# A change to a kernel

A Trainium2 kernel in raw Bass. Each change is traced through the code before it is run; then its result is given, and at the end why.

## The inputs

From the reference program:

~~~python
D_MODEL = 1024
BATCH = 1
SEQ = 256
DEPTH = 1
N_MIXERS = 4
MIX_WIDTH = D_MODEL // 4
HEAD_DIM = 64
N_HEADS = MIX_WIDTH // HEAD_DIM
CHUNK = 64
ROPE_THETA = 10000.0
NORM_EPS = 1e-6
NEG_INF = -1e30
CONV_W = 4
NSA_KV_GROUPS = 2
NSA_HPG = N_HEADS // NSA_KV_GROUPS
KV_WIDTH = NSA_KV_GROUPS * HEAD_DIM
CMP_LEN = 32
CMP_STRIDE = 16
SEL_BLOCK = 64
SEL_TOPK = 16
WINDOW = 512
WIN_QBLOCK = 128
SEL_QBLOCK = 32
FORCE_BONUS = 1e3
PEER_HEADS = 8
PEER_NKEYS = 128
PEER_EXPERTS = PEER_NKEYS * PEER_NKEYS
PEER_QDIM = 256
PEER_TOPK = 16
PEER_TCHUNK = 128
IN_WIDTHS = (
    MIX_WIDTH, MIX_WIDTH, MIX_WIDTH, MIX_WIDTH,
    MIX_WIDTH, MIX_WIDTH, MIX_WIDTH, N_HEADS, N_HEADS, MIX_WIDTH,
    MIX_WIDTH, KV_WIDTH, KV_WIDTH, KV_WIDTH, KV_WIDTH, KV_WIDTH, KV_WIDTH, 3 * N_HEADS,
    MIX_WIDTH, MIX_WIDTH, MIX_WIDTH, MIX_WIDTH,
)
IN_OFFSETS = tuple(int(v) for v in np.cumsum(IN_WIDTHS)[:-1])
N_IN = sum(IN_WIDTHS)
~~~

The reference program's inputs, by name, type and shape:

~~~text
x: float32 [1, 256, 1024]
norm1_g: float32 [1, 1024]
w_in: float32 [1, 1024, 4116]
hgrn_lb: float32 [1, 256]
hgrn_onorm_g: float32 [1, 256]
mlstm_conv_w: float32 [1, 4, 512]
mlstm_conv_b: float32 [1, 512]
mlstm_gate_b: float32 [1, 8]
mlstm_onorm_g: float32 [1, 256]
nsa_qnorm_g: float32 [1, 64]
nsa_knorm_g: float32 [1, 3, 64]
nsa_cmp_pe: float32 [1, 2, 32, 64]
nsa_cmp_w: float32 [1, 2, 2048, 64]
ret_onorm_g: float32 [1, 256]
w_up: float32 [1, 4, 256, 1024]
w_gate: float32 [1, 4, 1024, 1024]
w_out: float32 [1, 1024, 1024]
norm2_g: float32 [1, 1024]
peer_wq: float32 [1, 1024, 2048]
peer_keys: float32 [1, 8, 2, 128, 128]
peer_u: float32 [1, 16384, 1024]
peer_v: float32 [1, 16384, 1024]
~~~

## The kernel

This version passes the check below. Parts that the changes do not touch are left out, as marked.

~~~python
from contextlib import ExitStack
import concourse.bass as bass
from concourse import mybir
F32 = mybir.dt.float32
BF16 = mybir.dt.bfloat16
U32 = mybir.dt.uint32
ALU = mybir.AluOpType
ACT = mybir.ActivationFunctionType
AX = mybir.AxisListType.X
P = 128
T = 256
NT = T // P
D = 1024
KD = D // P
H = 4
HD = 64
NCMP = 15
CMPL = 32
CMPS = 16
CMPR = 3 * 16 + NCMP
PH = 8
PK = 16
NK = 128
EPS = 1e-6
NEG = -1e30
GONE = -3e38
SCALE = HD ** -0.5
UNIT = 2048
WSLOTS = 3
GROUP = 2
NG = NK // GROUP
URING = 4
TB = 8
NJ = NK // 2
NS = T // TB
WIDTHS = dict(hq=256, hf=256, hi=256, hg=256, mq=256, mk=256, mv=256, mi=4, mf=4, mo=256, nq=256,
              kc=128, vc=128, ks=128, vs=128, kw=128, vw=128, ng=12, rq=256, rk=256, rv=256, rg=256)
PROJ = [("hf",), ("hq",), ("rq",), ("rk",), ("nq",), ("ks", "kw"), ("mq",), ("mk",), ("kc", "vc"),
        ("mi", 28, "mf", 28, "ng"), ("rv",), ("hi",), ("vs", "vw"), ("hg",), ("mv",), ("mo",), ("rg",)]
FEATURES = (0, 1, 6, 7, 8)
SMALL = 9
RET, HG, ML, NSA = 3, 0, 1, 2
ORDER = [RET, HG, ML, NSA]
CONST_LATE = dict(ident=128, iota=128, iota16=16)
CONST_FRONT = dict(cos=64, sin=64, mneg=128, c01=384, retd=1536, reset=256, ones=256, cmpneg=32,
                   cmp01=32, sel=512, level=1024)
PARAMS = dict(g1=8, cw=16, cb=4, pe=64, gb=2, gh=256, gm=256, gr=256, gqk=512, gkc=128)
N_PROJ = len(PROJ)
N_GATE = 16
GATE_UNIT = N_PROJ
UP_UNIT = GATE_UNIT + N_GATE
OUT_UNIT = UP_UNIT + 4
WQ_UNIT = OUT_UNIT + 4
N_UNITS = WQ_UNIT + 8
SPLIT = [6, 7, 12, 14, 15, *range(GATE_UNIT, UP_UNIT)]
LEVELS = [0, 1, 2, 4, 8, 16, 32, 64, 128]
TR = {n: i for i, n in enumerate(
    ["rq", "rk", "qrot", "q", "ks", "kw", "mlgate", "mlden", "kcmp", "pc0", "pc1",
     "s0", "s1a", "s1b", "o3", "o0", "o1", "w0", "w1a", "w1b", "o2", "i", "g"])}
AV = {n: i for i, n in enumerate(["hg", "ret", "ml", "cmp", "sel", "win"])}
def offsets(table):
    out, at = {}, 0
    for name, n in table.items():
        out[name] = (at, n)
        at += n
    return out, at
def bcast(ap, n):
    return ap.unsqueeze(ap.ndim).to_broadcast([*ap.shape, n])
def repeat(ap, n, axis=1):
    shape = [*ap.shape]
    shape.insert(axis, n)
    return ap.unsqueeze(axis).to_broadcast(shape)
def build(nc, x, w_in, w_cmp, w_gate, w_up, w_out, wq, keys, u_tab, v_tab, g2, late, front, params, out):
# ... lines 74 to 76 left out
    with ExitStack() as ctx:
        def sem(name):
            return ctx.enter_context(nc.semaphore(name))
        TOP = 53200
        arena = ctx.enter_context(nc.sbuf_tensor("arena", [P, TOP], F32))
        ps = ctx.enter_context(nc.psum_tensor("ps", [P, 8, 512], F32))
        class Region:
            def __init__(self, start, end):
                self.at, self.end = start, end
            def take(self, n):
                a = self.at
                self.at += n
                assert self.at <= self.end, (self.at, self.end)
                return arena[:, a:a + n]
# ... lines 91 to 123 left out
        fr = Region(0, top)
        wring = fr.take(WSLOTS * UNIT).rearrange("p (s n) -> p s n", s=WSLOTS)
        wparts = fr.take(WSLOTS * UNIT).bitcast(BF16).rearrange("p (s w n) -> p s w n", s=WSLOTS, w=2)
        gates_w = fr.take(4 * KD * T)
        gates = gates_w.rearrange("p (m k t) -> p m k t", m=4, k=KD)
# ... lines 129 to 134 left out
        front_sb = fr.take(n_front)
        par_sb = fr.take(n_par)
        fm_h = fr.take(1024).rearrange("p (w n) -> p w n", w=2)
        fm_m = fr.take(1024).rearrange("p (f t) -> p f t", f=4)
# ... lines 139 to 142 left out
        attT = fr.take(6 * 512).rearrange("p (w f t) -> p w f t", w=6, f=2)
        bufA, bufB, bufC, bufD = (fr.take(n) for n in (1536, 1536, 1024, 1024))
        mtmp = bufA.rearrange("p (s n) -> p s n", s=3)
        obuf = fr.take(4 * 512).rearrange("p (m n) -> p m n", m=4)
        sqb = fr.take(512)
        small = fr.take(512)
        def const(name):
            o, n = (off_late if name in off_late else off_front)[name]
            return (late_sb if name in off_late else front_sb)[:, o:o + n]
        def par(name):
            o, n = off_par[name]
            return par_sb[:, o:o + n]
        ident = const("ident")
        xs1 = arena[:, 5 * UNIT:6 * UNIT].rearrange("p (a n) -> p a n", a=NT)
        xs2 = rt_big.rearrange("p (a n) -> p a n", a=NT)
        hgr = gates_w
        hg_bc = hgr[:, 0:512]
        hg_q, hg_k = hgr[:, 512:1024], hgr[:, 1024:1536]
        hg_d = hgr[:, 1536:2560].rearrange("p (s n) -> p s n", s=2)
        hg_e = hgr[:, 2560:3584].rearrange("p (s n) -> p s n", s=2)
        hg_qe = hgr[:, 3584:4608].rearrange("p (s n) -> p s n", s=2)
        hg_ke = hgr[:, 4608:5632].rearrange("p (s n) -> p s n", s=2)
        hg_a = hgr[:, 5632:6656]
        hg_off = hgr[:, 6656:7168]
        hg_t = hgr[:, 7168:7680]
        hg_tot = small[:, 16:18]
        kcp = [fm_h.rearrange("p w n -> p (w n)"), hgr[:, 7168:8192]]
        wcmp = hgr[:, 3072:7168].rearrange("p (l n) -> p l n", l=CMPL)
        ngT = bufC[:, 0:T]
        cmpx = bufA[0:CMPR, 0:2 * HD]
        rows = hgr[:, 768:2560].rearrange("p (w t) -> p w t", w=7)
        sgb = tm.rearrange("p a n -> p (a n)")[:, 0:NT * 780].rearrange("p (a n) -> p a n", a=NT)
        ropes = [b[:, 0:1024].rearrange("p (a h n) -> p a h n", a=NT, h=16) for b in (bufA, bufB, bufC)]
        ropes.append(bufD[:, 0:1024].rearrange("p (a h n) -> p a h n", a=NT, h=16))
        r16 = small[:, 408:424]
        r8 = small[:, 440:448]
        kdup = obuf[:, 0:2, :].rearrange("p m n -> p (m n)").rearrange("p (a h r n) -> p a h r n", a=NT, h=4, r=2)
        qn = obuf[:, 2, :].rearrange("p (a n) -> p a n", a=NT)
        tmh = tm.rearrange("p a (h n) -> p a h n", n=HD)
        cv = bufC[:, 0:1024].rearrange("p (f t) -> p f t", f=4)
        csg = bufD[:, 0:1024].rearrange("p (f t) -> p f t", f=4)
        retA = bufA.rearrange("p (h n) -> p h n", h=H)
        mlW = bufB.rearrange("p (h n) -> p h n", h=H)
        gcol = small[:, 32:40]
        enm = small[:, 40:48]
        att_s = [bufA[:, 0:1024], bufB[:, 0:1024]]
        att_p = [bufC[:, 0:1024], bufD[:, 0:1024]]
        zsum = small[:, 64:88].rearrange("p (i n) -> p i n", i=3)
        nmx = small[:, 96:112].rearrange("p (i n) -> p i n", i=2)
# ... lines 192 to 196 left out
        pcT = bufB[0:NCMP, 0:1024]
        wslot = lambda n: wring[:, n % WSLOTS, :]
        wpart = lambda m, w: wparts[:, SPLIT.index(m) % WSLOTS, w, :]
        unit_size = lambda m: KD * 76 if m == SMALL else UNIT
        def head_norm(o):
            return o.rearrange("p (g n) -> p g n", n=HD)
        def scored(ap4):
            return ps[:, 2:6, 0:384]
        x_loaded, stored = [sem(f"x_loaded{a}") for a in range(NT)], sem("stored")
        late_loaded, front_loaded, params_loaded, g2_loaded = (sem("late_loaded"), sem("front_loaded"),
                                                               sem("params_loaded"), sem("g2_loaded"))
        w_loaded = [sem(f"w_loaded{i}") for i in range(WSLOTS)]
        u_loaded = [sem(f"u_loaded{i}") for i in range(URING)]
        dve_done, act_done, pool_done = sem("dve_done"), sem("act_done"), sem("pool_done")
        rms_ready, root_ready, xs_ready = sem("rms_ready"), sem("root_ready"), sem("xs_ready")
        xt_full, xn_ready = sem("xt_full"), sem("xn_ready")
        proj_full, proj_done = sem("proj_full"), sem("proj_done")
# ... lines 214 to 216 left out
        hg_full, hg_copied = sem("hg_full"), sem("hg_copied")
        qk_ms_ready, qk_root = sem("qk_ms_ready"), sem("qk_root")
        qk_normed, rope_pool, roped, kdup_ready, qn_ready = (sem("qk_normed"), sem("rope_pool"), sem("roped"),
                                                             sem("kdup_ready"), sem("qn_ready"))
        tr_full, tr_taken = sem("tr_full"), sem("tr_taken")
# ... lines 222 to 250 left out
        stream += [(w_out[i], (y_full, i + 1)) for i in range(4)]
        stream += [(wq[i], (q_full, i + 1)) for i in range(8)]
        def wait_low(eng, m):
            eng.wait_ge(wlo_ready, SPLIT.index(m) + 1)
        def columns_low(eng, n):
            if isinstance(n, int) and n <= 2 * GROUP:
                eng.wait_ge(lo_first, n)
            else:
                eng.wait_ge(lo_ready, n - 2 * GROUP)
        block = ctx.enter_context(nc.Block())
        @block.sync
        def _(sp):
            for a in range(NT):
                sp.dma_start(xres[:, a, :], x[:, a, :]).then_inc(x_loaded[a], 16)
            sp.dma_start(late_sb, late).then_inc(late_loaded, 16)
            sp.dma_start(par_sb, params).then_inc(params_loaded, 16)
            for n, (src, _) in enumerate(stream):
                if n >= WSLOTS:
                    if n - WSLOTS not in SPLIT:
                        sp.wait_ge(*stream[n - WSLOTS][1])
                    else:
                        wait_low(sp, n - WSLOTS)
                z = unit_size(n)
                sp.dma_start(wslot(n)[:, 0:z], src[:, 0:z]).then_inc(w_loaded[n % WSLOTS], 16)
                if n == 0:
                    sp.dma_start(front_sb, front).then_inc(front_loaded, 16)
                    sp.dma_start(g2_sb, g2).then_inc(g2_loaded, 16)
                if n == N_PROJ:
                    sp.wait_ge(av_full, AV["hg"] + 1)
                    sp.dma_start(wcmp.rearrange("p l n -> p (l n)"), w_cmp).then_inc(cmp_loaded, 16)
                if n == WQ_UNIT + 1:
                    sp.wait_ge(up_add, 12)
                    sp.wait_ge(up_mul, 16)
                    for s in range(URING):
                        sp.dma_start(uring[:, s], u_tab[s].rearrange("p (j n) -> p j n", j=GROUP)
                                     ).then_inc(u_loaded[s], 16)
            sp.wait_ge(*stream[N_UNITS - WSLOTS][1])
            sp.dma_start(wslot(N_UNITS), keys).then_inc(w_loaded[N_UNITS % WSLOTS], 16)
            for a in range(NT):
                sp.wait_ge(y2_ready, a + 1)
                sp.dma_start(out[a * P:(a + 1) * P, :], xres[:, a, :]).then_inc(stored, 16)
            sp.wait_ge(stored, 16 * NT)
        @block.tensor
        def _(pe):
            mm, tp = nc.tensor.matmul, nc.tensor.transpose
            def turn_x(src, ready_at):
                for a in range(NT):
                    pe.wait_ge(xs_ready, ready_at + a)
                    for k in range(KD):
                        last = tp(ps[:, 2 + k // 2, (k % 2) * T + a * P:(k % 2) * T + (a + 1) * P],
                                  src[:, a, k * P:(k + 1) * P], ident)
                last.then_inc(xt_full, 1)
            def mm3(o, sta, mov, start, stop):
                mm(o, sta[0], mov[0], start=start, stop=False)
                mm(o, sta[0], mov[1], start=False, stop=False)
                return mm(o, sta[1], mov[0], start=False, stop=stop)
            def parts(m):
                return [wpart(m, w).rearrange("p (k n) -> p k n", k=KD) for w in range(2)]
            xn_parts = [xnp[:, 0], xnp[:, 1]]
            def feature_tiles(bank, m, x, halves=None):
# ... lines 311 to 321 left out
                return last
            def token_tiles(bank, m, x, merging=False):
                w = wslot(m).rearrange("p (k n) -> p k n", k=KD) if m not in SPLIT else parts(m)
                for a in range(NT):
# ... lines 326 to 335 left out
            def wait_unit(n):
                if n not in SPLIT:
                    pe.wait_ge(w_loaded[n % WSLOTS], 16 * (n // WSLOTS + 1))
                else:
                    wait_low(pe, n)
# ... lines 341 to 355 left out
            def gate(i):
                u = N_PROJ + i
                wait_low(pe, u)
                pe.wait_ge(proj_done, u - 1)
                feature_tiles(u % 2, u, xn_parts).then_inc(proj_full, 1)
# ... lines 361 to 384 left out
            def av(name, weights, values, blocks=None):
                n = AV[name]
                if n >= 1:
                    pe.wait_ge(av_taken, n)
                for a in range(NT):
                    for h in range(H):
                        parts = range(a + 1)
                        for s in parts:
                            last = mm(ps[:, 7, a * 256 + h * HD:a * 256 + (h + 1) * HD], weights(a, s, h),
                                      values(s, h), start=(s == 0), stop=(s == a))
                last.then_inc(av_full, 1)
            def tri(buf):
                return lambda a, s, h: buf[:, h, (a + s) * P:(a + s + 1) * P]
            def tr_begin(name):
                if TR[name]:
                    pe.wait_ge(tr_taken, TR[name])
            def turn_heads(name, src):
                tr_begin(name)
                for f in range(2):
                    for a in range(NT):
                        last = tp(ps[:, 6, f * T + a * P:f * T + (a + 1) * P], src(f, a), ident)
                last.then_inc(tr_full, 1)
            def full_scores(q, k, full):
                for h in range(H):
                    f, r = h // 2, slice(64 * (h % 2), 64 * (h % 2) + 64)
                    mm(ps[:, 2 + h, 0:T], k[r, f, 0:P], q[r, f, :], start=True, stop=True)
                    last = mm(ps[:, 2 + h, T:T + P], k[r, f, P:T], q[r, f, P:T], start=True, stop=True)
                last.then_inc(full, 1)
            def att_scores(n, which, a):
                b = 2 + 2 * (n % 2)
                if n >= 2:
                    pe.wait_ge(att_max, n - 1)
                for h in range(H):
                    f, r = h // 2, slice(64 * (h % 2), 64 * (h % 2) + 64)
                    w = (a + 1) * P
                    last = mm(ps[:, b + h % 2, f * T:f * T + w], attT[r, 2, f, a * P:(a + 1) * P],
                              attT[r, 4 + which, f, 0:w], start=True, stop=True)
                last.then_inc(att_full, 1)
            def att_turn(n, a, names):
                pe.wait_ge(att_exp, n + 1)
                p = att_s[n % 2].rearrange("p (h n) -> p h n", h=H)
                for s, name in enumerate(names):
                    tr_begin(name)
                    for h in range(H):
                        last = tp(ps[:, 6, h * P:(h + 1) * P], p[:, h, s * P:(s + 1) * P], ident)
                    last.then_inc(tr_full, 1)
# ... lines 431 to 443 left out
            def turn_out(name, m, ready_at):
                pe.wait_ge(o_ready, ready_at)
                turn_heads(name, lambda f, a: obuf[:, m, a * 256 + f * P:a * 256 + (f + 1) * P])
# ... lines 447 to 473 left out
            def piece(n):
                a, k0 = n // 2, KD // 2 * (n % 2)
                for k in range(k0, k0 + KD // 2):
                    last = mm(ps[:, 13 % 2, a * 256:(a + 1) * 256], xn1[:, k, a * P:(a + 1) * P], w13[:, k, :],
                              start=(k == 0), stop=(k == KD - 1))
                return last
# ... lines 480 to 641 left out
            def u_group(s, g, gelus=True):
                if gelus:
                    pe.wait_ge(gelu_done, g - 1)
                for j in range(GROUP):
                    columns_low(pe, g * GROUP + j + 1)
                    for k in range(KD):
                        o = ps[:, s % 2, j * T:(j + 1) * T]
                        h_, l_ = whi[:, s % 2, j, k * P:(k + 1) * P], wlo[:, s % 2, j, k * P:(k + 1) * P]
                        mm(o, h_, xhi[:, k, :], start=(k == 0), stop=False)
                        mm(o, h_, xlo[:, k, :], start=False, stop=False)
                        last = mm(o, l_, xhi[:, k, :], start=False, stop=(k == KD - 1))
                last.then_inc(group_full, 1)
            def spread(s, n):
                pe.wait_ge(oh_ready, n + 1)
                for t in range(TB):
                    o = ps[:, 6 + s % 2, t * NJ:(t + 1) * NJ]
                    mm(o, oh1[:, s % 2, t, :], oh2h[:, s % 2, t, :], start=True, stop=False)
                    last = mm(o, oh1[:, s % 2, t, :], oh2l[:, s % 2, t, :], start=False, stop=True)
                last.then_inc(g_full, 1)
# ... lines 661 to 677 left out
            with pe.Fori(NG // 8, NG // 4) as i:
                for s in range(4):
                    spread(s, i * 4 + s - NS)
                    u_group(s, i * 4 + s)
            def v_group(s, g, first=False):
                pe.wait_ge(alo_ready, g + 1)
                b = s % 2
# ... lines 685 to 720 left out
        def _(act):
            act_fn = nc.scalar.activation
            count = [0]
            def link(ins):
                count[0] += 1
                ins.then_inc(act_done, 1)
                act.wait_ge(act_done, count[0])
            def signal(ins, s, value):
                ins.then_inc(s, 1)
                act.wait_ge(s, value)
            def w_high(m):
                act.wait_ge(w_loaded[m % WSLOTS], 16 * (m // WSLOTS + 1))
                n = SPLIT.index(m)
                if n >= WSLOTS:
                    done, value = stream[SPLIT[n - WSLOTS]][1]
                    act.wait_ge(done, value)
                elif n == WSLOTS - 1:
                    act.wait_ge(xt_full, 1)
                act_fn(wpart(m, 0), wslot(m), ACT.Copy).then_inc(whi_ready, 1)
            def x_high(n, dst, src):
                for i in range(2):
                    act.wait_ge(xn_ready, 2 * n + i + 1)
                    act_fn(dst[:, 4 * i:4 * i + 4, :], src[:, 4 * i:4 * i + 4, :], ACT.Copy
                           ).then_inc(xhi_ready, 1)
            def evacuate(u):
# ... lines 746 to 767 left out
                for m in {4: [6], 5: [7], 10: [12], 12: [14, 15], 14: [17], 15: [18]}.get(u, []):
                    w_high(m)
            def gate(i, high_too=True):
                u = N_PROJ + i
                act.wait_ge(proj_full, u + 1)
                m, k = ORDER[i // 4], 2 * (i % 4)
                signal(act_fn(gates[:, m, k:k + 2, :].rearrange("p k t -> p (k t)"), ps[:, u % 2, :],
                              ACT.Sigmoid), proj_done, u + 1)
                if high_too and u + WSLOTS in SPLIT:
                    w_high(u + WSLOTS)
            def hg_exp(li):
# ... lines 779 to 783 left out
                L = LEVELS[li]
# ... lines 785 to 804 left out
            def take_turned(name, dst, src=None, fn=ACT.Copy):
                act.wait_ge(tr_full, TR[name] + 1)
                signal(act_fn(dst, ps[:, 6, :] if src is None else src, fn), tr_taken, TR[name] + 1)
            def root(ready, at, dst, src, s):
                act.wait_ge(ready, at)
                signal(act_fn(dst, src, ACT.Sqrt), s, at)
# ... lines 811 to 825 left out
            evacuate(9)
            root(qk_ms_ready, 1, r16, r16, qk_root)
            evacuate(10)
            act.wait_ge(ng_turned, 1)
# ... lines 830 to 856 left out
            signal(act_fn(sgb.rearrange("p a n -> p (a n)"), tmg.rearrange("p a n -> p (a n)"), ACT.Sigmoid),
                   sig_ready, 1)
            w_high(19)
            act.wait_ge(cmp_full, 1)
            signal(act_fn(cmpx, ps[0:CMPR, 7, 0:2 * HD], ACT.Copy), cmp_copied, 1)
            gate(0)
            act.wait_ge(cmp_sorted, 1)
            signal(act_fn(kcs.rearrange("p w n -> p (w n)"), ps[0:NCMP, 7, 256:256 + 4 * HD], ACT.Copy), cmp_out, 1)
            root(kc_ms, 1, small[0:NCMP, 450:452], small[0:NCMP, 450:452], kc_root)
            gate(1), gate(2)
            act.wait_ge(av_taken, AV["ml"] + 1)
            signal(act_fn(sqb, obuf[:, ML, :], ACT.Square), o_square, 3)
            root(o_ms, 3, r8, r8, o_root)
            act.wait_ge(tr_full, TR["kcmp"] + 1)
            signal(act_fn(kcT[:, 0:32].rearrange("p (g n) -> p g n", g=2)[:, :, 0:NCMP],
                          ps[:, 6, 0:32].rearrange("p (g n) -> p g n", g=2)[:, :, 0:NCMP], ACT.Copy),
                   tr_taken, TR["kcmp"] + 1)
            gate(3)
            act.wait_ge(cs_ready, 1)
            signal(act_fn(cmpT, cmpS, ACT.Exp), ce_ready, 1)
            gate(4)
            for a in range(NT):
                take_turned(f"pc{a}", pcT[:, a * 512:(a + 1) * 512], ps[0:NCMP, 6, :])
            def att_exps(n, a):
                act.wait_ge(att_max, n + 1)
                w = (a + 1) * P
                p = att_s[n % 2].rearrange("p (h n) -> p h n", h=H)
                for h in range(H):
                    last = act_fn(p[:, h, 0:w], p[:, h, 0:w], ACT.Exp, bias=nmx[:, n % 2, h:h + 1], scale=SCALE,
                                  accum_out=zsum[:, 1 + n // 2, a * H + h:a * H + h + 1])
                signal(last, att_exp, n + 1)
            def att_take(n, names):
                for s, name in enumerate(names):
                    take_turned(name, att_p[n % 2][:, s * 512:(s + 1) * 512])
            gate(5)
            att_exps(0, 0)
            att_exps(1, 1)
            gate(6)
            att_take(0, ["s0"])
            gate(7, high_too=False)
            att_take(1, ["s1a", "s1b"])
            w_high(GATE_UNIT + 7 + WSLOTS)
            gate(8)
            att_exps(2, 0)
            gate(9)
            def take_out(name, m):
                take_turned(name, outsT[:, m].rearrange("p f t -> p (f t)"))
            take_out("o3", RET)
            gate(10)
            take_out("o0", HG)
# ... lines 907 to 914 left out
            gate(14), gate(15)
            take_out("o2", NSA)
            act_fn(small[:, 9:10], ident[:, 0:1], ACT.Sqrt)
            root(rms_ready, 2, zs[:, 4:6], zs[:, 2:4], root_ready)
            x_high(1, xhi, xn2T)
            def high(s, at):
                act.wait_ge(u_loaded[s % 4], at)
                for j in range(GROUP):
                    act_fn(whi[:, s % 2, j], uring[:, s % 4, j], ACT.Copy).then_inc(hi_ready, 1)
# ... lines 924 to 933 left out
            def reload(table, load, s):
                act.dma_start(uring[:, s], table[bass.ds(load, 1)].rearrange("o p (j n) -> p (o j) n", j=GROUP)
                              ).then_inc(u_loaded[s], 16)
            def u_step(i, s, table=u_tab, skip=0, last=False):
                g = i * 4 + s
                act.wait_ge(group_full, g + 1)
                act_fn(hbuf[:, bass.ds(g * GROUP, GROUP), :].rearrange("p j t -> p (j t)"), ps[:, s % 2, :],
                       ACT.Gelu).then_inc(gelu_done, 1)
                if last:
                    act.wait_ge(g_taken, NS)
                    a_high(0, 0)
                high(s + 2, i * 16 + (16 if s < 2 else 32))
                columns_low(act, g * GROUP + 2 * GROUP)
                reload(table, g + 1 + URING - skip, (s + 1) % URING)
# ... lines 948 to 964 left out
            def a_high(s, g):
                act_fn(ahi[:, s % 2].rearrange("p j t -> p (j t)"),
                       hbuf[:, bass.ds(g * GROUP, GROUP), :].rearrange("p j t -> p (j t)"), ACT.Copy
                       ).then_inc(ahi_ready, 1)
# ... lines 969 to 972 left out
            def v_step(i, s, loads=True):
                g = i * 4 + s
                act.wait_ge(group_full, g + NG + 1)
                a_high(s, g + 2)
                high(s + 2, i * 16 + NG * 4 + (16 if s < 2 else 32))
                if loads:
                    columns_low(act, g * GROUP + NK + 2 * GROUP)
                    reload(v_tab, g + 1 + URING, (s + 1) % URING)
# ... lines 981 to 993 left out
        def _(dve):
            v = nc.vector
            count = [0]
            def link(ins):
                count[0] += 1
                ins.then_inc(dve_done, 1)
                dve.wait_ge(dve_done, count[0])
            def signal(ins, s, value):
                ins.then_inc(s, 1)
                dve.wait_ge(s, value)
            def rms(n, xs, st, g, dst, high, low):
                if n == 0:
                    for a in range(NT):
                        dve.wait_ge(x_loaded[a], 16)
                        link(v.tensor_tensor_reduce(xs[:, a, :], xres[:, a, :], xres[:, a, :], 1.0, 0.0, ALU.mult,
                                                    ALU.add, st[:, a:a + 1]))
                    dve.wait_ge(params_loaded, 16)
                else:
                    link(v.tensor_reduce(st[:, 0:2], st[:, 24:32].rearrange("p (a q) -> p a q", a=NT), AX, ALU.add))
                    dve.wait_ge(g2_loaded, 16)
                signal(v.tensor_scalar(st[:, 2:4], st[:, 0:2], 1.0 / D, EPS, ALU.mult, ALU.add),
                       rms_ready, n + 1)
                dve.wait_ge(root_ready, n + 1)
                link(v.reciprocal(st[:, 6:8], st[:, 4:6]))
                for a in range(NT):
                    signal(v.tensor_scalar(xs[:, a, :], xres[:, a, :], st[:, 6 + a:7 + a], None, ALU.mult),
                           xs_ready, 2 * n + a + 1)
                dve.wait_ge(xt_full, n + 1)
                for i in range(2):
                    signal(v.tensor_tensor(dst[:, 4 * i:4 * i + 4, :],
                                           ps[:, 2 + 2 * i:4 + 2 * i, :].rearrange("p b (k t) -> p (b k) t", k=2),
                                           bcast(g[:, 4 * i:4 * i + 4], T), ALU.mult), xn_ready, 2 * n + i + 1)
                for i in range(2):
                    dve.wait_ge(xhi_ready, 2 * n + i + 1)
                    c = slice(4 * i, 4 * i + 4)
                    signal(v.tensor_tensor(low[:, c, :], dst[:, c, :], high[:, c, :], ALU.subtract),
                           xlo_ready, 2 * n + i + 1)
            def mean_squares(dst, src, n):
                link(v.tensor_reduce(dst, src, AX, ALU.add))
                return v.tensor_scalar(dst, dst, 1.0 / HD, EPS, ALU.mult, ALU.add)
            rms(0, xs1, small, par("g1"), xn1, xnp[:, 0], xnp[:, 1])
            dve.wait_ge(front_loaded, 16)
            dve.wait_ge(hg_logs, 1)
            link(v.scalar_tensor_tensor(hg_d[:, 0, :], fm_h[:, 0, :], 0.0, hg_t, ALU.min, ALU.subtract))
# ... lines 1038 to 1044 left out
            def hg_diff(li):
                if li >= 3:
                    dve.wait_ge(hg_e_ready, li - 2)
                L = LEVELS[li]
                b4 = hg_bc.rearrange("p (b w l) -> p b w l", w=2, l=L)
                d4 = hg_d[:, li % 2, :].rearrange("p (b w l) -> p b w l", w=2, l=L)
                n = 512 // (2 * L)
                mid = b4[:, :, 0, L - 1:L].unsqueeze(2)
                if L < 64:
                    ins = v.tensor_tensor(d4, b4, mid.to_broadcast([P, n, 2, L]), ALU.subtract)
                else:
                    ins = v.tensor_tensor(d4[:, :, 0, :], b4[:, :, 0, :],
                                          b4[:, :, 0, L - 1:L].to_broadcast([P, n, L]), ALU.subtract)
                signal(ins, hg_d_ready, li)
            def hg_query(li):
                dve.wait_ge(hg_e_ready, li)
                if li >= 3:
                    dve.wait_ge(hg_full, li - 1)
                signal(v.tensor_tensor(hg_qe[:, li % 2, :], hg_e[:, li % 2, :], hg_q, ALU.mult),
                       hg_qe_ready, li)
                signal(v.tensor_tensor(hg_ke[:, li % 2, :], hg_e[:, li % 2, :], hg_k, ALU.mult),
                       hg_ke_ready, li)
            def hg_copy(li):
                dve.wait_ge(hg_full, li + 1)
                b = 2 + 2 * (li % 2)
                if LEVELS[li] == 128:
                    ins = v.tensor_copy(hg_off.rearrange("p (r n) -> p r n", r=2), ps[:, b:b + 2, 0:256])
                else:
                    mask = repeat(const("level")[:, li * P:(li + 1) * P].bitcast(U32), 4)
                    for r in range(2):
                        ins = v.copy_predicated(hg_a[:, 512 * r:512 * (r + 1)].rearrange("p (c n) -> p c n", c=4),
                                                mask, ps[:, b + r, :].rearrange("p (c n) -> p c n", c=4))
                        if r == 0:
                            link(ins)
                signal(ins, hg_copied, li + 1)
            hg_diff(1)
            hg_copy(0)
            nsa8 = tm[:, :, 512:1024]
            sq = obuf[:, 0:2, :]
            for li in range(1, 9):
                if li < 7:
                    hg_diff(li + 1)
                hg_query(li)
                if li >= 2:
                    hg_copy(li - 1)
                if li == 7:
                    dve.wait_ge(proj_done, 6)
                    link(v.tensor_tensor(sq, nsa8, nsa8, ALU.mult))
                    signal(mean_squares(r16, sq.rearrange("p a (h n) -> p (a h) n", n=HD), 16), qk_ms_ready, 1)
            hg_copy(8)
            dve.wait_ge(proj_done, 10)
            gb = par("gb")
            R = rows[0:4]
            link(v.tensor_scalar(R[:, 3, :], R[:, 3, :], gb[0:4, 0:1], None, ALU.add))
            signal(v.tensor_scalar(R[:, 4, :], R[:, 4, :], gb[0:4, 1:2], None, ALU.add), ml_f, 1)
            dve.wait_ge(qk_root, 1)
            link(v.reciprocal(r16, r16))
            n4 = nsa8.rearrange("p a (h n) -> p a h n", n=HD)
            link(v.tensor_tensor(n4, n4, bcast(r16.rearrange("p (a h) -> p a h", a=NT), HD), ALU.mult))
            signal(v.tensor_tensor(nsa8, nsa8, repeat(par("gqk"), NT), ALU.mult), qk_normed, 1)
            cos4 = repeat(const("cos").rearrange("p (a n) -> p a n", a=NT), 16, axis=2)
            sin4 = repeat(const("sin").rearrange("p (a n) -> p a n", a=NT), 16, axis=2)
            x1, x2 = tmh[:, :, :, 0:32], tmh[:, :, :, 32:64]
            link(v.tensor_tensor(ropes[0], x1, cos4, ALU.mult))
            link(v.tensor_tensor(ropes[1], x2, sin4, ALU.mult))
            dve.wait_ge(rope_pool, 2)
            dve.wait_ge(qn_ready, 1)
            signal(v.tensor_tensor(x1, ropes[0], ropes[1], ALU.subtract), roped, 1)
            signal(v.tensor_tensor(x2, ropes[2], ropes[3], ALU.add), roped, 2)
            dve.wait_ge(ml_logs, 1)
            one4 = const("ones")[0:4, :]
            link(v.scalar_tensor_tensor(R[:, 0, :], R[:, 4, :], 0.0, R[:, 2, :], ALU.min, ALU.subtract))
            link(v.tensor_tensor_scan(R[:, 1, :], one4, R[:, 0, :], 0.0, ALU.mult, ALU.add))
            link(v.tensor_tensor(R[:, 5, :], R[:, 3, :], R[:, 1, :], ALU.subtract))
            link(v.tensor_tensor_scan(R[:, 6, :], one4, R[:, 5, :], 0.0, ALU.mult, ALU.max))
# ... lines 1120 to 1122 left out
            dve.wait_ge(proj_done, 8)
            cw, cb = par("cw"), par("cb")
            for f in range(4):
                link(v.tensor_scalar(cv[:, f, :], fm_m[:, f, :], cw[:, 4 * f + 3:4 * f + 4], cb[:, f:f + 1],
# ... lines 1127 to 1134 left out
            def out_norm(n, src, dst, gain):
                dve.wait_ge(o_square, n)
                signal(mean_squares(r8, head_norm(sqb), 8), o_ms, n)
                dve.wait_ge(o_root, n)
                link(v.reciprocal(r8, r8))
                ins = v.tensor_tensor(head_norm(dst), head_norm(src), bcast(r8, HD), ALU.mult)
                return ins
            def gain(dst, g):
                d3 = dst.rearrange("p (a n) -> p a n", a=NT)
                link(v.tensor_tensor(d3, d3, repeat(g, NT), ALU.mult))
            dve.wait_ge(tr_full, TR["kw"] + 1)
            signal(out_norm(1, ps[:, 7, :], obuf[:, HG, :], None), av_taken, 1)
            gain(obuf[:, HG, :], par("gh"))
            dve.wait_ge(ret_full, 1)
            signal(v.tensor_tensor(retA, ps[:, 2:6, 0:384],
                                   const("retd").rearrange("p (h n) -> p h n", h=H), ALU.mult), ret_a_ready, 1)
            signal(out_norm(2, ps[:, 7, :], obuf[:, RET, :], None), av_taken, 2)
            gain(obuf[:, RET, :], par("gr"))
            dve.wait_ge(conv_sig, 1)
            signal(v.tensor_tensor(cv, cv, csg, ALU.mult), conv_ready, 1)
# ... lines 1155 to 1165 left out
            dve.wait_ge(ml_e_ready, 1)
            link(v.tensor_tensor(mlW, mlW, repeat(const("c01"), H), ALU.mult))
            dve.wait_ge(ml_full, 1)
            signal(v.tensor_tensor(mlW, mlW, ps[:, 2:6, 0:384], ALU.mult), ml_w_ready, 1)
# ... lines 1170 to 1172 left out
            def gated(m, c, at):
                o = obuf[:, m, :].rearrange("p (a n) -> p a n", a=NT)
                signal(v.tensor_tensor(o, o, sgb[:, :, c:c + 256], ALU.mult), o_ready, at)
            gated(RET, 512, 1)
            gated(HG, 0, 2)
            dve.wait_ge(cmp_out, 1)
# ... lines 1179 to 1182 left out
            dve.wait_ge(kc_root, 1)
            link(v.reciprocal(kr, kr))
            kv3 = kcs[:, 0, :].rearrange("p (g n) -> p g n", g=2)
            link(v.tensor_tensor(kv3, kv3, bcast(kr, HD), ALU.mult))
            k4 = kcn.rearrange("p (g r n) -> p g r n", g=2, r=2)
            signal(v.tensor_tensor(k4, repeat(kv3, 2, axis=2),
# ... lines 1189 to 1238 left out
            def weigh(i, name, first):
                z = zsum[:, i, :]
                link(v.reciprocal(z, z))
                z4 = z.rearrange("p (a h) -> p a h", a=NT)
                link(v.tensor_tensor(z4, z4, sgb[:, :, 768 + i:780:3], ALU.mult))
                dve.wait_ge(av_full, AV[name] + 1)
                o = obuf[:, NSA, :] if first else sqb
                signal(v.tensor_tensor(head_norm(o), head_norm(ps[:, 7, :]), bcast(z, HD), ALU.mult),
                       av_taken, AV[name] + 1)
# ... lines 1248 to 1284 left out
            def top16(values, index, src, tmp):
                link(v.max(values[:, 0:8], src))
                link(v.max_index(index[:, 0:8], values[:, 0:8], src))
                link(v.match_replace(tmp, values[:, 0:8], src, GONE))
                link(v.max(values[:, 8:16], tmp))
                link(v.max_index(index[:, 8:16], values[:, 8:16], tmp))
# ... lines 1291 to 1307 left out
            for w in range(2):
# ... lines 1309 to 1313 left out
                for a in range(NT):
                    link(v.tensor_tensor(rt_big.rearrange("p (n j) -> p n j", j=PK),
                                         bcast(posf[:, a * 128:(a + 1) * 128], PK),
                                         repeat(const("iota16"), 128), ALU.is_equal))
                    link(v.tensor_tensor(eq, eq, repeat(if_[:, a, w::2, :], PK, axis=2), ALU.mult))
                    link(v.tensor_reduce(picked[:, w, a, :], rt_big.rearrange("p (n j) -> p n j", j=PK), AX,
                                         ALU.add))
# ... lines 1321 to 1323 left out
            link(v.tensor_reduce(z16, v3, AX, ALU.add))
            link(v.reciprocal(z16, z16))
            signal(v.tensor_tensor(v3, v3, bcast(z16, PK), ALU.mult), routed, 1)
            dve.wait_ge(tr_full, TR["i"] + 1)
            link(v.tensor_copy(i1T, ps[:, 6, 0:T]))
# ... lines 1329 to 1333 left out
            signal(v.tensor_tensor(glT, ps[:, 6, 0:T], ghT, ALU.subtract), tr_taken, TR["g"] + 1)
            def one_hots(s, n, half, first=False):
                tokens, columns = bass.ds(n * TB, TB), slice(half * NJ, (half + 1) * NJ)
                if not first:
                    dve.wait_ge(oh_ready, n + half * NS)
                v.tensor_tensor(eq2, repeat(const("iota")[:, columns], TB), bcast(i2T[:, tokens], NJ), ALU.is_equal
                                ).then_inc(eq_ready, 1)
                v.tensor_tensor(oh1[:, s], repeat(const("iota"), TB), bcast(i1T[:, tokens], NK), ALU.is_equal)
                dve.wait_ge(eq_ready, n + half * NS + 1)
                v.tensor_tensor(oh2h[:, s], eq2, bcast(ghT[:, tokens], NJ), ALU.mult)
                v.tensor_tensor(oh2l[:, s], eq2, bcast(glT[:, tokens], NJ), ALU.mult).then_inc(oh_ready, 1)
            def times_g(s, n, half):
                dve.wait_ge(g_full, n + half * NS + 1)
                h_ = hbuf[:, half * NJ:(half + 1) * NJ, bass.ds(n * TB, TB)]
                v.tensor_tensor(h_, h_, ps[:, 6 + s, :].rearrange("p (t j) -> p j t", t=TB), ALU.mult
                                ).then_inc(g_taken, 1)
# ... lines 1350 to 1359 left out
            def a_low(s, g):
                dve.wait_ge(ahi_ready, g + 1)
                v.tensor_tensor(alo[:, s % 2].rearrange("p j t -> p (j t)"),
                                hbuf[:, bass.ds(g * GROUP, GROUP), :].rearrange("p j t -> p (j t)"),
                                ahi[:, s % 2].rearrange("p j t -> p (j t)"), ALU.subtract
                                ).then_inc(alo_ready, 1)
            a_low(0, 0)
            a_low(1, 1)
            def v_step(i, s, spreads=False):
                g = i * 2 + s
                if spreads:
                    one_hots(1 - s, g + 1, 1)
                    times_g(s, g, 1)
                dve.wait_ge(group_full, g + NG + 1)
                a_low(s, g + 2)
# ... lines 1375 to 1385 left out
                    v_step(i, s)
            for a in range(NT):
                dve.wait_ge(y2_full, a + 1)
                v.tensor_tensor(xres[:, a, :].rearrange("p (c n) -> p c n", c=2),
                                xres[:, a, :].rearrange("p (c n) -> p c n", c=2),
                                ps[:, 2 + 2 * a:4 + 2 * a, :], ALU.add).then_inc(y2_ready, 1)
        @block.gpsimd
        def _(pool):
            g = nc.gpsimd
            def w_low(m):
                pool.wait_ge(whi_ready, SPLIT.index(m) + 1)
                g.tensor_tensor(wpart(m, 1), wslot(m), wpart(m, 0), ALU.subtract
                                ).then_inc(wlo_ready, 1)
            for m in SPLIT[:2]:
                w_low(m)
            w_low(12)
            pool.wait_ge(qk_normed, 1)
            cos4 = repeat(const("cos").rearrange("p (a n) -> p a n", a=NT), 16, axis=2)
            sin4 = repeat(const("sin").rearrange("p (a n) -> p a n", a=NT), 16, axis=2)
            g.tensor_copy(qn, tm[:, :, 512:768]).then_inc(qn_ready, 1)
            g.tensor_tensor(ropes[2], tmh[:, :, :, 0:32], sin4, ALU.mult).then_inc(rope_pool, 1)
            g.tensor_tensor(ropes[3], tmh[:, :, :, 32:64], cos4, ALU.mult).then_inc(rope_pool, 1)
            pool.wait_ge(roped, 2)
            for a in range(NT):
                g.tensor_copy(kdup[:, a], repeat(tmh[:, a, 12:16, :], 2, axis=2)).then_inc(kdup_ready, 1)
            w_low(14), w_low(15)
            pool.wait_ge(av_full, AV["hg"] + 1)
            pool.wait_ge(proj_done, 9)
            pool.wait_ge(params_loaded, 16)
            done = 0
            def one_by_one(ins):
                nonlocal done
                done += 1
                ins.then_inc(kcp_ready, 1)
                pool.wait_ge(kcp_ready, done)
            wait_low(pool, 15)
            for half in range(2):
                kc4 = kcp[half].rearrange("p (w g t) -> p w g t", w=2, g=2)
                for grp in range(2):
                    r, other = slice(64 * grp, 64 * grp + 64), slice(64 - 64 * grp, 128 - 64 * grp)
                    one_by_one(g.memset(kc4[other, :, grp, :], 0.0))
                    for w in range(2):
                        pe_ = par("pe")[r, w * CMPL + half * CMPS:w * CMPL + (half + 1) * CMPS]
                        one_by_one(g.tensor_tensor(kc4[r, w, grp, :].rearrange("p (n l) -> p n l", l=CMPS),
                                                   fm_c[r, w, :].rearrange("p (n l) -> p n l", l=CMPS),
                                                   repeat(pe_, T // CMPS), ALU.add))
            for m in SPLIT[5:]:
                w_low(m)
            for u in range(4, 16):
                k = 2 * (u % 4)
# ... lines 1436 to 1440 left out
            def low(s, at, hi_at):
                pool.wait_ge(u_loaded[s % 4], at)
                for j in range(GROUP):
                    pool.wait_ge(hi_ready, hi_at + j)
                    g.tensor_tensor(wlo[:, s % 2, j], uring[:, s % 4, j], whi[:, s % 2, j], ALU.subtract
                                    ).then_inc(lo_ready, 1)
            def step(i, s):
                l = i * 4 + s
                pool.wait_ge(group_full, l + 1)
                low(s + 2, i * 16 + (16 if s < 2 else 32), l * GROUP + 2 * GROUP + 1)
# ... lines 1451 to 1455 left out
def kernel(x, norm1_g, w_in, hgrn_lb, hgrn_onorm_g, mlstm_conv_w, mlstm_conv_b, mlstm_gate_b,
# ... lines 1457 to 1463 left out
    def tiles(w):
        return np.ascontiguousarray(w.reshape(-1, P, w.shape[1]).transpose(1, 0, 2))
    def slot(w):
        t = tiles(w).reshape(P, -1)
        return t
# ... lines 1469 to 1553 left out
    args = [nc.dram_tensor(f"in_{n}", a.shape, mybir.dt.from_np(a.dtype), kind="ExternalInput").ap()
            for n, a in arrays.items()]
    out = nc.dram_tensor("out", (T, D), F32, kind="ExternalOutput").ap()
# ... lines 1557 to 1560 left out
~~~

## The check

Each version is built for the chip and then run in the instruction-level simulator with its race detector on. The run must end, and the outputs must be finite and agree with the reference within bounds. A version can fail by a data race, a semaphore race, a deadlock, NaN or inf, wrong values, a read of memory that it has not written, or a refusal by the build. The simulator fills memory that was never written with NaN and refuses most reads of bytes that still belong to an earlier tile.

## Change 1, to the kernel above

~~~diff
--- before.py
+++ after.py
@@ -168,7 +168,7 @@
         hg_tot = small[:, 16:18]
         kcp = [fm_h.rearrange("p w n -> p (w n)"), hgr[:, 7168:8192]]
         wcmp = hgr[:, 3072:7168].rearrange("p (l n) -> p l n", l=CMPL)
-        ngT = bufC[:, 0:T]
+        ngT = obuf[:, NSA, 0:T]
         cmpx = bufA[0:CMPR, 0:2 * HD]
         rows = hgr[:, 768:2560].rearrange("p (w t) -> p w t", w=7)
         sgb = tm.rearrange("p a n -> p (a n)")[:, 0:NT * 780].rearrange("p (a n) -> p a n", a=NT)
@@ -263,7 +263,6 @@
             for a in range(NT):
                 sp.dma_start(xres[:, a, :], x[:, a, :]).then_inc(x_loaded[a], 16)
             sp.dma_start(late_sb, late).then_inc(late_loaded, 16)
-            sp.dma_start(par_sb, params).then_inc(params_loaded, 16)
             for n, (src, _) in enumerate(stream):
                 if n >= WSLOTS:
                     if n - WSLOTS not in SPLIT:
@@ -273,6 +272,7 @@
                 z = unit_size(n)
                 sp.dma_start(wslot(n)[:, 0:z], src[:, 0:z]).then_inc(w_loaded[n % WSLOTS], 16)
                 if n == 0:
+                    sp.dma_start(par_sb, params).then_inc(params_loaded, 16)
                     sp.dma_start(front_sb, front).then_inc(front_loaded, 16)
                     sp.dma_start(g2_sb, g2).then_inc(g2_loaded, 16)
                 if n == N_PROJ:
@@ -874,9 +874,10 @@
             gate(3)
             act.wait_ge(cs_ready, 1)
             signal(act_fn(cmpT, cmpS, ACT.Exp), ce_ready, 1)
-            gate(4)
+            gate(4, high_too=False)
             for a in range(NT):
                 take_turned(f"pc{a}", pcT[:, a * 512:(a + 1) * 512], ps[0:NCMP, 6, :])
+            w_high(GATE_UNIT + 4 + WSLOTS)
             def att_exps(n, a):
                 act.wait_ge(att_max, n + 1)
                 w = (a + 1) * P
@@ -1007,10 +1008,8 @@
                         dve.wait_ge(x_loaded[a], 16)
                         link(v.tensor_tensor_reduce(xs[:, a, :], xres[:, a, :], xres[:, a, :], 1.0, 0.0, ALU.mult,
                                                     ALU.add, st[:, a:a + 1]))
-                    dve.wait_ge(params_loaded, 16)
                 else:
                     link(v.tensor_reduce(st[:, 0:2], st[:, 24:32].rearrange("p (a q) -> p a q", a=NT), AX, ALU.add))
-                    dve.wait_ge(g2_loaded, 16)
                 signal(v.tensor_scalar(st[:, 2:4], st[:, 0:2], 1.0 / D, EPS, ALU.mult, ALU.add),
                        rms_ready, n + 1)
                 dve.wait_ge(root_ready, n + 1)
@@ -1019,6 +1018,7 @@
                     signal(v.tensor_scalar(xs[:, a, :], xres[:, a, :], st[:, 6 + a:7 + a], None, ALU.mult),
                            xs_ready, 2 * n + a + 1)
                 dve.wait_ge(xt_full, n + 1)
+                dve.wait_ge(g2_loaded if n else params_loaded, 16)
                 for i in range(2):
                     signal(v.tensor_tensor(dst[:, 4 * i:4 * i + 4, :],
                                            ps[:, 2 + 2 * i:4 + 2 * i, :].rearrange("p b (k t) -> p (b k) t", k=2),
@@ -1085,6 +1085,12 @@
                 if li < 7:
                     hg_diff(li + 1)
                 hg_query(li)
+                if li == 8:
+                    dve.wait_ge(qk_root, 1)
+                    link(v.reciprocal(r16, r16))
+                    n4 = nsa8.rearrange("p a (h n) -> p a h n", n=HD)
+                    link(v.tensor_tensor(n4, n4, bcast(r16.rearrange("p (a h) -> p a h", a=NT), HD), ALU.mult))
+                    signal(v.tensor_tensor(nsa8, nsa8, repeat(par("gqk"), NT), ALU.mult), qk_normed, 1)
                 if li >= 2:
                     hg_copy(li - 1)
                 if li == 7:
@@ -1097,11 +1103,6 @@
             R = rows[0:4]
             link(v.tensor_scalar(R[:, 3, :], R[:, 3, :], gb[0:4, 0:1], None, ALU.add))
             signal(v.tensor_scalar(R[:, 4, :], R[:, 4, :], gb[0:4, 1:2], None, ALU.add), ml_f, 1)
-            dve.wait_ge(qk_root, 1)
-            link(v.reciprocal(r16, r16))
-            n4 = nsa8.rearrange("p a (h n) -> p a h n", n=HD)
-            link(v.tensor_tensor(n4, n4, bcast(r16.rearrange("p (a h) -> p a h", a=NT), HD), ALU.mult))
-            signal(v.tensor_tensor(nsa8, nsa8, repeat(par("gqk"), NT), ALU.mult), qk_normed, 1)
             cos4 = repeat(const("cos").rearrange("p (a n) -> p a n", a=NT), 16, axis=2)
             sin4 = repeat(const("sin").rearrange("p (a n) -> p a n", a=NT), 16, axis=2)
             x1, x2 = tmh[:, :, :, 0:32], tmh[:, :, :, 32:64]
@@ -1398,13 +1399,13 @@
                                 ).then_inc(wlo_ready, 1)
             for m in SPLIT[:2]:
                 w_low(m)
-            w_low(12)
             pool.wait_ge(qk_normed, 1)
             cos4 = repeat(const("cos").rearrange("p (a n) -> p a n", a=NT), 16, axis=2)
             sin4 = repeat(const("sin").rearrange("p (a n) -> p a n", a=NT), 16, axis=2)
             g.tensor_copy(qn, tm[:, :, 512:768]).then_inc(qn_ready, 1)
             g.tensor_tensor(ropes[2], tmh[:, :, :, 0:32], sin4, ALU.mult).then_inc(rope_pool, 1)
             g.tensor_tensor(ropes[3], tmh[:, :, :, 32:64], cos4, ALU.mult).then_inc(rope_pool, 1)
+            w_low(12)
             pool.wait_ge(roped, 2)
             for a in range(NT):
                 g.tensor_copy(kdup[:, a], repeat(tmh[:, a, 12:16, :], 2, axis=2)).then_inc(kdup_ready, 1)
~~~

### Trace

1. The diff, in order.
 - `ngT` goes from `bufC[:, 0:T]` to `obuf[:, NSA, 0:T]`.
 - The `params` load moves behind unit 0 on the `sp` queue.
 - ACT's `gate(4)` loses its high copy. `w_high(GATE_UNIT + 4 + WSLOTS)` runs after the two `pc` takes.
 - In `rms` the waits on `params_loaded` and `g2_loaded` move down behind `xt_full`.
 - The three vector operations that end in `qk_normed` move into the level loop at `li == 8`, before `hg_copy(7)`. They touch `r16`, `nsa8` and `gqk`.
 - On Pool, `w_low(12)` moves from before the `qk_normed` wait to after the two rope products.

2. Params. Who reads `par_sb` before its load ends? In `rms(0)`, the operations up to `xs_ready` read `xres`, `st` and immediates. The first parameter operand is `g[:, 4 * i:4 * i + 4]`. Directly above it stands `dve.wait_ge(g2_loaded if n else params_loaded, 16)`. Each of these semaphores has one DMA of 16, so 16 means that all of its data has landed. Later DVE readers (`gqk`, `gb`, `cw`) follow on the same engine, and Pool waits for itself. ACT work that uses projected data comes behind `xn_ready`. This closes.

3. Second norm. For n = 1, `xt_full` reaches 2 and then `g2_loaded` is 16 before `g` is read. The statistics do not read `g2_sb`. This closes.

4. `w_high(24)`. Can its delay close a cycle? GATE_UNIT is 17, so the unit is 17 + 4 + 3 = 24. `SPLIT.index(24)` is 5 + 7 = 12, and its predecessor in the part slot is `SPLIT[9]` = 21, which is gate 4, already evacuated by ACT. PE's user of unit 24 is gate 7, which also needs `proj_done` at 23, so ACT must have run `gate(5)`. ACT runs `gate(5)` after the `pc` takes and after this high copy. PE therefore cannot be past the `pc` turns only by way of gate 7. `whi_ready` is still raised in the order 23, 24, 25, so Pool's `SPLIT.index(m) + 1` keeps its meaning: 24 is increment 13. This closes on the printed lines.

5. `w_low(12)`. `SPLIT.index(12)` is 2, so it waits for `whi_ready` at 3 and raises `wlo_ready` to 3. It still precedes `w_low(14)`, so the count keeps its meaning. Unit 15 overwrites ring slot 0 only after `wait_low(sp, 12)`. Can Pool be stuck at `qk_normed` while its producer needs low 12? The producer needs `qk_root`, which follows `evacuate(9)`. Unit 9's slot is freed by unit 6, whose low copy is first in Pool's list. No cycle arises from this. However, the old wait for `whi_ready` at 3 is gone from in front of the `qn` and rope writes. What it ordered is taken up in step 11.

6. Early `qk_normed`. At `li == 7`, DVE raises `qk_ms_ready` to 1 after `proj_done` at 6. ACT's `root(qk_ms_ready, 1, r16, r16, qk_root)` stands after `evacuate(9)`. At `li == 8`, DVE runs `hg_query(8)`, waits for `qk_root` at 1, and completes reciprocal, multiply, multiply, each with `link` or `signal`. Each same-engine dependency has its wait; by the Trainium skill (VectorE page), DRAIN alone does not make a same-engine read-after-write safe. `nsa8` has its data through the `proj_done` wait.

7. Does the early wait hold up PE? `hg_copy(7)` and `hg_copy(8)` now follow `qk_root`. Level 8 uses banks 2 and 3, whose earlier user is level 6, copied at `li == 7`, so `hg_copied` is already 7. Only a PE wait for `hg_copied` at 8 or 9 before projection 9 would lock. The PE sequence, `proj` and `hg_level` are left out, so this cannot be settled either way.

8. The new place of `ngT`. NSA is 2, so `ngT` is `obuf[:, 2, 0:256]`. The same setup has `qn = obuf[:, 2, :]`, all 128 partitions and columns 0 to 511. Pool writes it with `g.tensor_copy(qn, tm[:, :, 512:768])`. With `NT` = 2 and 256 columns per `a`, the `a = 0` half fills exactly columns 0 to 255, where `ngT` lies. Does anything order PE's read of `ngT` before this write?

9. The life of `ngT` is partly left out. Unit 9 is `("mi", 28, "mf", 28, "ng")`, so its gates reach SBUF in `evacuate(9)`. They are turned by PE, and ACT takes the result after `act.wait_ge(ng_turned, 1)`, which stands after `evacuate(10)`. PE's read thus starts after unit 9's evacuation and ends with `ng_turned`.

10. The chain to Pool's write is now: `evacuate(9)`, `qk_root` = 1, the three DVE operations, `qk_normed` = 1, `tensor_copy(qn, ...)`. ACT does not wait for `ng_turned` before `qk_root`. DVE's other waits up to there include `hg_e_ready` at 8, `hg_full` at 7 and `proj_done` at 6, and none is on `ng_turned`. Pool's earlier waits are `whi_ready` at 1 and 2, from evacuations 4 and 5.

11. What ordered the old pair? `ngT` in `bufC` met `ropes[2]`, which Pool writes after `qk_normed`. At that time Pool had passed `whi_ready` at 3, which ACT raises inside `evacuate(10)`, after PE's projection 10. PE matmuls complete in program order, so a turn issued before unit 10 was complete. DVE had also passed `hg_full` at 9. The diff removes both in front of `qn`, and the move places `ngT` under Pool's first write. `hg_full` at 7 would help only if PE turned `ng` before level 6. That level is complete before DVE's `qk_ms_ready`, and this seems unlikely, though its PE line is left out.

12. Can the other direction hold, the gates being written after `qn`? `ng_turned` is awaited by ACT with no wait on `qn_ready`, so no such order exists either. Either way PE's transpose read and Pool's copy are unordered. If Pool wins, the gates in `ngT` are overwritten too, but the race itself is met first.

13. Weighing. Steps 2 to 5 close. Step 7 leaves a hidden possibility of deadlock. Step 10 leaves PE's read of `obuf[:, 2, 0:256]` and Pool's write of the same bytes with no printed wait between them. The forecast is a data race on SBUF, with deadlock a distant second.

Verdict before the run: it fails with a data race (chance of passing: 17 in 100).

### Result

The version failed with a data race.

~~~text
RaceCondition: Single-core race (core 0)
WRITE(arena) without proper synchronization with prior op READ(arena) which is PE instruction #305, but this WRITE is only synchronized with PE instructions through #288.
Prior Instruction I-519 :  PE Matmult wait:S[proj_done]>=10 out=[dt.float32@ps_set+3072:[[4096, 128], [1, 12]]] in=[dt.float32@arena_set+3457344:[[53200, 12], [1, 12]], dt.float32@arena_set+3452598:[[53200, 12], [1, 128]]] start_tensor_calc=True stop_tensor_calc=True is_transpose=True tile_size=(32, 128) tile_position=(64, 0) 
Current Instruction I-6428 :  PL TensorCopy wait:S[qk_normed]>=1 out=[dt.float32@arena_set+47798:[[53200, 128], [1, 512]]] in=[dt.float32@arena_set+33438:[[53200, 128], [1024, 2], [1, 256]]]  update:S[qn_ready]++1
~~~

## Trying a fix

Steps 8 to 11 found this fault. PE instruction #305, waiting for `proj_done` at 10, reads `ngT`. Pool's `TensorCopy` writes `qn` from 47798, and PE's operand at 3452598 is 64 * 53200 + 47798. `qk_normed` orders Pool only through PE #288. The write must follow `ng_turned`.

~~~diff
--- before.py
+++ after.py
@@ -1403,4 +1403,5 @@
             cos4 = repeat(const("cos").rearrange("p (a n) -> p a n", a=NT), 16, axis=2)
             sin4 = repeat(const("sin").rearrange("p (a n) -> p a n", a=NT), 16, axis=2)
+            pool.wait_ge(ng_turned, 1)
             g.tensor_copy(qn, tm[:, :, 512:768]).then_inc(qn_ready, 1)
             g.tensor_tensor(ropes[2], tmh[:, :, :, 0:32], sin4, ALU.mult).then_inc(rope_pool, 1)
~~~

`ng_turned` at 1 orders PE's reads of `ngT` before Pool's copy, and the early `qk_normed`, the new `ngT` and the later `w_low(12)` all stay. The risk is a deadlock if PE turned the gates behind projection 12, which needs that low copy. The 16 matmuls that fit between #288 and #305 make the turn likely to follow projection 10 directly. A left-out user of the rope buffers could still race, but that weighs less. Chance of passing: 86 in 100.

The patched version passed the check.

The pass confirms that the added wait closes the race and brings no deadlock; the patched version was not run on a chip. It cures the fault with the one order that was missing. It gives up the overlap of Pool's `qn` copy and rope products with PE's turn. The same wait on DVE before the `signal` that raises `qk_normed` would give the same order; it was not run, and the PE lines that would rule out a deadlock are left out. The forecast's placing of the turn after projection 10 guessed at left-out PE lines.

## Why change 1 failed

The rule, from the Trainium skill's architecture page: engines run in parallel, and unsynchronized access to the same memory is a real hazard. Before the change `ngT` lay in `bufC`, and Pool's write there stood behind `w_low(12)`, fed by `w_high` in `evacuate(10)`, and behind the last two `hg_copy` calls. If PE turned the gates after projection 10, as the try reads #305, projection 10's completion did not cover the read, and of these waits the `hg_full` waits in the `hg_copy` calls remain to order it. The lines that would show this are left out. A chip could be harmed if Pool's copy lands first, because PE would turn query values as gates (not run).

The trace in hindsight. The forecast was right. Steps 8 to 10 decided it, and they hold: `obuf[:, 2, 0:256]` is shared, and the chain to `qk_normed` holds no wait on the turn.

Step 11's "a turn issued before unit 10 was complete" and its remark on level 6 rest on left-out PE lines; the bound at #288 fits the latter.

Step 7's doubt about a lock is settled: the patched version keeps the hoisted `qk_normed` block and runs to the end. The moved loads, the late `w_high(24)`, the moved `w_low(12)` and the new place of `ngT` also stand in it.

To carry over. When a scratch view is moved into a buffer or a handshake is hoisted, list every other view of the bytes concerned and check that the next writer's wait chain includes the last reader's completion, not only the producer's.
